# A change to a kernel

A Trainium2 kernel in Tile. Each change is traced through the code before it is run; then its result is given, and at the end why.

## The inputs

From the reference program:

~~~python
D_MODEL = 1024
BATCH = 1
SEQ = 128
DEPTH = 2
DEC_BATCH = 1
DEC_SEQ = 512
PAST_LEN = 128
GRID_W = 64
HEAD_DIM = 64
D_SSM = D_MODEL // 2
SSM_GROUP_CH = 16
SSM_GROUPS = D_SSM // SSM_GROUP_CH
SSM_STATE = 64
N_HEADS_WIN = D_MODEL // (2 * HEAD_DIM)
N_KV_WIN = N_HEADS_WIN // 4
GRP_WIN = N_HEADS_WIN // N_KV_WIN
N_HEADS_GLB = D_MODEL // (2 * HEAD_DIM)
N_KV_GLB = N_HEADS_GLB // 4
GRP_GLB = N_HEADS_GLB // N_KV_GLB
D_WIN = N_HEADS_WIN * HEAD_DIM
D_KV_WIN = N_KV_WIN * HEAD_DIM
D_GLB = N_HEADS_GLB * HEAD_DIM
D_KV_GLB = N_KV_GLB * HEAD_DIM
WINDOW = 128
WIN_BLK = 128
N_SUB = 1 + 2 * WINDOW // WIN_BLK
Q_BLK = 128
ROPE_BASE = 10000.0
D_FF = 4 * D_MODEL
LN_EPS = 1e-5
RMS_EPS = 1e-6
ATTN_SCALE = HEAD_DIM ** -0.5
DEEPNORM_ALPHA = (2.0 * DEPTH) ** 0.25
DEEPNORM_BETA = (8.0 * DEPTH) ** -0.25
NEG_INF = -1e30
IN_SIZES = (D_SSM, D_WIN, D_KV_WIN, D_KV_WIN, D_GLB, D_KV_GLB, D_KV_GLB, D_MODEL, D_MODEL, D_MODEL)
N_IN = sum(IN_SIZES)
~~~

The reference program's inputs, by name, type and shape:

~~~text
x_prompt: float32 [1, 128, 1024]
x_sample: float32 [1, 512, 1024]
state_ssm: float32 [1, 2, 2, 2, 32, 64]
cache_k_win: float32 [1, 2, 128, 2, 64]
cache_v_win: float32 [1, 2, 128, 2, 64]
cache_k_glb: float32 [1, 2, 128, 2, 64]
cache_v_glb: float32 [1, 2, 128, 2, 64]
c: float32 [1, 1024]
c_ctx: float32 [1024]
w_mod: float32 [2, 1024, 6144]
b_mod: float32 [2, 6144]
w_in: float32 [2, 1024, 5120]
ssm_lam_re: float32 [2, 2, 32, 64]
ssm_lam_im: float32 [2, 2, 32, 64]
ssm_log_step: float32 [2, 2, 32]
ssm_b_re: float32 [2, 2, 32, 64, 16]
ssm_b_im: float32 [2, 2, 32, 64, 16]
ssm_c_re: float32 [2, 2, 32, 16, 64]
ssm_c_im: float32 [2, 2, 32, 16, 64]
ssm_d: float32 [2, 512]
w_glu: float32 [2, 512, 512]
sink_win: float32 [2, 8]
q_norm_glb: float32 [2, 64]
k_norm_glb: float32 [2, 64]
w_br_ssm: float32 [2, 512, 1024]
w_br_win: float32 [2, 512, 1024]
w_br_glb: float32 [2, 512, 1024]
w_out: float32 [2, 1024, 1024]
ln1_g: float32 [2, 1024]
ln1_b: float32 [2, 1024]
w_up: float32 [2, 1024, 4096]
w_down: float32 [2, 4096, 1024]
ln2_g: float32 [2, 1024]
ln2_b: float32 [2, 1024]
~~~

## The kernel

This version passes the check below. Parts that the changes do not touch are left out, as marked.

~~~python
import concourse.bass as bass
import concourse.tile as tile
from concourse import mybir
F32 = mybir.dt.float32
F32R = mybir.dt.float32r
BF = mybir.dt.bfloat16
I32 = mybir.dt.int32
AF = mybir.ActivationFunctionType
ALU = mybir.AluOpType
AX = mybir.AxisListType
PSUM = bass.MemoryType.PSUM
DRAM = bass.MemoryType.DRAM
DEPTH = 2
NT = 5
D = 1024
NCH = 84
ALPHA = (2.0 * DEPTH) ** 0.25
LN_EPS = 1e-5
RMS_EPS = 1e-6
SCALE = 64 ** -0.5
WBUFS = 4
AHEAD = ((0, 1, 4, 2, 4, 1), (1, 0, 1, 2, 4, 1))
UA = 3
PREP = (0, 8, 0, 8)
AFF = 0
SPLITS = ((0, 3), (3, 5))
def net(tc, I, O, depth=DEPTH, dbg=None):
    nc = tc.nc
    V, S, G, T, SY = nc.vector, nc.scalar, nc.gpsimd, nc.tensor, nc.sync
    dbg = dbg or {}
    def ap(t, off, dims):
        return bass.AP(tensor=t.tensor, offset=t.offset + off, ap=[list(d) for d in dims])
    def bc(t, off, n):
        return ap(t, off, [[0, 128], [1, n]])
    def dump(name, t):
        if name in dbg:
            SY.dma_start(dbg[name], t)
    base = tc.alloc_tile_pool(name="base", bufs=1, reuse_waits="tile")
    dram = tc.alloc_tile_pool(name="dram", bufs=1, space=DRAM)
    ps = tc.alloc_tile_pool(name="ps", bufs=1, space=PSUM)
    def bank(tag, bufs):
        return ps.tile([128, 512], F32, name="p_" + tag, tag=tag, bufs=bufs)
    mlp = [False]
    turn = [0]
    def pg():
        turn[0] += 1
        return psc() if mlp[0] and turn[0] % 5 in (1, 3, 4) else bank("g", 2)
    def psc():
        return bank("sc", 3)
    def ppt():
        return bank("pt", 2)
    def ppv():
        return bank("pv", 1)
    late = []
    def const(name, shape, later=False):
        t = base.tile(shape, F32, name=name)
        if later:
            late.append((t, name))
        else:
            SY.dma_start(t, I[name])
        return t
    ident = const("ident", [128, 128])
    condT = const("condT", [128, 8, 2])
    bmodT = base.tile([128, 6, 8], F32, name="bmodT")
    lnT = const("lnT", [128, DEPTH, 4, 8], True)
    rope = const("rope", [128, 4, 3, 32], True)
    identb = base.tile([128, 128], BF, name="identb")
    V.tensor_copy(identb, ident)
    maskb = base.tile([128, 384], BF, name="maskb")
    mh = base.tile([128, 8], F32, name="mh")
    V.memset(mh, -0.5)
    scond = base.tile([128, 8, 32], F32, name="scond")
    V.memset(scond, 0.0)
    S.activation(scond[:, :, 0:2], condT, AF.Silu)
    modc = [base.tile([128, 6, 8, 2], F32, name="modc")] * depth
    affA = [base.tile([128, 2, 8, 2], F32, name="affA")] * depth
    affB = [base.tile([128, 2, 8, 2], F32, name="affB")] * depth
    x_d = dram.tile([640, D], F32, name="x_d")
    g_d = [dram.tile([4, D], F32, name=f"g_d{l}") for l in range(depth)]
    u_d = [dram.tile([4, 128, 8, NCH], F32, name=f"u_d{l}") for l in range(depth)]
    y_d = [dram.tile([512, 8, NCH], F32, name=f"y_d{l}") for l in range(depth)]
    q_d = [dram.tile([NT, 128, 512], F32, name=f"q_d{l}") for l in range(depth)]
    s_d = [dram.tile([2, 8, 128, NT * 128], F32, name=f"s_d{l}") for l in range(depth)]
    inop_d = [dram.tile([8, 128, 1024], F32, name=f"inop_d{l}") for l in range(depth)]
    ctab_d = [dram.tile([8, 128, 1024], F32, name=f"ctab_d{l}") for l in range(depth)]
    kk_d = [dram.tile([32, 16, 240], F32, name=f"kk_d{l}") for l in range(depth)]
    mg_d = [dram.tile([128, 32, 128], F32, name=f"mg_d{l}") for l in range(depth)]
    lam8 = [base.tile([128, 2, 2, 32], F32, name="lam8")] * depth
    wp = tc.alloc_tile_pool(name="wp", bufs=1, reuse_waits="tile")
    cnt = {"w": 0, "h": 0}
    def raw_tile(src):
        raw = wp.tile([128, 1024], F32, name="raw", tag="raw", bufs=4)
        SY.dma_start(raw, src)
        return raw
    def split(hi, lo, src, half=False):
        if half:
            S.activation(hi, src, AF.Copy, scale=0.5)
            V.scalar_tensor_tensor(lo, src, 0.5, hi, op0=ALU.mult, op1=ALU.subtract)
        else:
            S.activation(hi, src, AF.Copy)
            V.tensor_tensor(lo, src, hi, op=ALU.subtract)
    def wtile(src, K, slot=None):
        raw = raw_tile(src)
        out = []
        for i in range(2):
            if slot is not None:
                hi, lo = slot(), slot()
            else:
                hi = wp.tile([128, 512], F32R, name="whi", tag="whi", bufs=WBUFS)
                lo = wp.tile([128, 512], F32R, name="wlo", tag="wlo", bufs=WBUFS)
# ... lines 111 to 115 left out
    def cols(ws, a, b):
        return [(x_[:, a:b], y_[:, a:b]) for x_, y_ in ws]
    def tok(a, t0, t1):
        if not isinstance(a, tuple):
            return a[:, t0:t1, :]
        i = 0 if t0 < SPLITS[0][1] else 1
        return a[i][:, t0 - SPLITS[i][0]:t1 - SPLITS[i][0], :]
    def mm_fm(out, ws, acts, t0, t1, ks=None, first=True, last=True):
        n = len(acts)
        for k in ks or range(n):
            ah, al = acts[k]
            wh, wl = ws[k]
            T.matmul(out, wh, tok(ah, t0, t1), start=(first and k == 0), stop=False)
            T.matmul(out, wh, tok(al, t0, t1), start=False, stop=False)
            T.matmul(out, wl, tok(ah, t0, t1), start=False, stop=(last and k == n - 1))
    def mm_tm(out, ws, acts, t, first=True, last=True):
        n = len(acts)
        for k in range(n):
            ah, al = acts[k]
            wh, wl = ws[k]
            ah, al = (tok(z, t, t + 1)[:, 0] for z in (ah, al))
            T.matmul(out, ah, wh, start=(first and k == 0), stop=False)
            T.matmul(out, ah, wl, start=False, stop=False)
            T.matmul(out, al, wh, start=False, stop=(last and k == n - 1))
    def mods_steps(l, rounds, tmp, tmp2=None, acc=False):
        if rounds[0] == 0:
            SY.dma_start(bmodT, I["bmodT"][:, l])
        for r in rounds:
# ... lines 144 to 165 left out
            for q in range(4):
                vec = 2 * r + q // 2
                if vec in (2, 5):
                    P = slice(32 * q, 32 * q + 2)
# ... lines 170 to 175 left out
    def affine(l, w):
        sh, sc = (0, 1) if w == 0 else (3, 4)
        A, B = affA[l][:, w], affB[l][:, w]
        V.tensor_scalar(A, modc[l][:, sc], 1.0, None, op0=ALU.add)
        if w == 0 and l == 0:
            V.tensor_copy(B, modc[l][:, sh])
            return
        g, b = (lnT[:, l - 1, 2], lnT[:, l - 1, 3]) if w == 0 else (lnT[:, l, 0], lnT[:, l, 1])
        V.tensor_tensor(B, A, b.unsqueeze(2).to_broadcast([128, 8, 2]), op=ALU.mult)
        V.tensor_tensor(B, B, modc[l][:, sh], op=ALU.add)
        V.tensor_tensor(A, A, g.unsqueeze(2).to_broadcast([128, 8, 2]), op=ALU.mult)
    def new_h():
        return tuple(tuple(wp.tile([128, 8, t1 - t0, 128], F32R, name=n + str(i), tag=n + str(i), bufs=1)
                           for i, (t0, t1) in enumerate(SPLITS)) for n in ("hh", "hl"))
    def build_h(l, w, h, t, src, tp):
        hh, hl = h
        c = 0 if t == 0 else 1
        for half in range(2):
# ... lines 194 to 197 left out
            hf = tp.tile([128, 4, 128], F32, name="hf", tag="hf", bufs=2)
# ... lines 199 to 205 left out
            i = 0 if t < SPLITS[0][1] else 1
            ks, ti = slice(half * 4, half * 4 + 4), t - SPLITS[i][0]
            split(hh[i][:, ks, ti], hl[i][:, ks, ti], hf)
    def hacts(h):
        return [tuple(tuple(z[:, k] for z in p) for p in h) for k in range(8)]
    def ln_stat(st):
        mv = wp.tile([128, 2], F32, name="mv", tag="mv", bufs=3)
        V.bn_aggr(mv, st)
        ve = wp.tile([128, 3], F32, name="ve", tag="ve", bufs=3)
        V.tensor_scalar(mv[:, 1:2], mv[:, 1:2], LN_EPS, None, op0=ALU.add)
        V.tensor_copy(ve[:, 0:1], mv[:, 0:1])
        G.tensor_tensor(ve[:, 1:2], mv[:, 1:2], mh[:, 0:1], op=ALU.pow)
        return ve
    def ln_tile(z, st):
        ve = ln_stat(st)
        V.scalar_tensor_tensor(ve[:, 2:3], ve[:, 0:1], -1.0, ve[:, 1:2], op0=ALU.mult, op1=ALU.mult)
        S.activation(z, z, AF.Identity, scale=ve[:, 1:2], bias=ve[:, 2:3])
    def s5_prep(l, pp, after=None, use=None):
        pq = ppt
        def t32(name, n=1):
            return pp.tile([128, 32] if n == 1 else [128, n, 32], F32, name=f"{name}_{l}")
        lre, lim, lst = t32("lre"), t32("lim"), t32("lst")
        if after is not None:
            for z in (lre, lim, lst):
                G.tensor_copy(z[:, 0:1], after)
# ... lines 231 to 234 left out
        def tt(o, a, b, op):
            V.tensor_tensor(o, a, b, op=op)
        def ts(o, a, s1, s2, o0, o1=None):
            if o1 is None:
                V.tensor_scalar(o, a, s1, None, op0=o0)
            else:
                V.tensor_scalar(o, a, s1, s2, op0=o0, op1=o1)
        MAGIC = 12582912.0
        def poly(o, r, cs):
            ts(o, r, cs[0], cs[1], ALU.mult, ALU.add)
            for c in cs[2:]:
                tt(o, o, r, ALU.mult)
                ts(o, o, c, None, ALU.add)
        tmp = [t32(f"tmp{i}") for i in range(4)]
        ti = pp.tile([128, 32], I32, name=f"ti_{l}")
        def expm1(o, x, plus1=False):
            k, r, p2, q = tmp
            ts(k, x, 1.4426950408889634, MAGIC, ALU.mult, ALU.add)
# ... lines 253 to 269 left out
        step, xr, th, E, cm1, sn = (t32(n) for n in ("step", "xr", "th", "E", "cm1", "sn"))
        expm1(step, lst, plus1=True)
        tt(xr, lre, step, ALU.mult)
        tt(th, lim, step, ALU.mult)
# ... lines 274 to 293 left out
        Pw = pp.tile([128, 2, 9, 32], F32, name=f"Pw_{l}")
# ... lines 295 to 304 left out
        big = [pp.tile([128, 4, 32], F32, name=f"big{i}_{l}") for i in range(2)]
# ... lines 306 to 333 left out
        ec = pp.tile([128, 2, 8, 32], F32, name=f"ec_{l}")
        ei = pp.tile([128, 2, 8, 32], F32, name=f"ei_{l}")
# ... lines 336 to 339 left out
        dP = pp.tile([128, 8], F32, name=f"dP_{l}")
        SY.dma_start(dP, I["ssm_d"][:, l])
        delta = pp.tile([128, 16], F32, name=f"delta_{l}")
        SY.dma_start(delta, I["delta"])
        KK = pp.tile([128, 8, 144], F32, name=f"KK_{l}")
        yield
        for b in range(8):
            gs = slice(4 * b, 4 * b + 4)
            def pt(name, shape, bufs=1):
                return pp.tile(shape, F32, name=name, tag=f"{name}_{l}", bufs=bufs)
# ... lines 350 to 361 left out
            def vw(t, r_):
                return t[:, r_].unsqueeze(2).to_broadcast([128, 4, 8, 16])
            def ew(t, r_):
                return t[:, r_, :, gs].rearrange("p t g -> p g t").unsqueeze(3).to_broadcast([128, 4, 8, 16])
            def row():
                r = pp.tile([128, D], F32, name="prow", tag="row", bufs=3 if l else 6)
                return r.rearrange("p (r q t o) -> p r q t o", r=2, q=4, t=8)
# ... lines 369 to 375 left out
            PE_ = V if l else G
# ... lines 377 to 396 left out
            for r_ in range(2):
# ... lines 398 to 403 left out
                S.activation(io[:, r_], p.rearrange("p (a b) -> p a b", a=4), AF.Copy)
            if use is not None:
                use[0](b, io)
            else:
# ... lines 408 to 414 left out
    def phase_a(l, h):
        if l == 0:
            pp0 = tc.alloc_tile_pool(name="prep", bufs=1, side="right", reuse_waits="tile")
            s5_use = []
            prep = s5_prep(0, pp0, use=s5_use)
        qp = tc.alloc_tile_pool(name=f"qp{l}", bufs=1, reuse_waits="tile")
        def f10(name):
            return qp.tile([128, 4 * 8 * NCH], F32, name=name, tag="F10", bufs=2)
        if l == 0:
            xin = tc.alloc_tile_pool(name="xin", bufs=1, reuse_waits="tile")
            SY.dma_start(bmodT, I["bmodT"][:, 0])
            xt = xin.tile([128, NT, D], F32, name="xt")
            sel = xin.tile([128, 2], F32, name="sel")
            V.reduce_sum(sel, ident.rearrange("p (q z) -> p z q", q=4)[:, 0:2], axis=AX.X)
            h = new_h()
            H = hacts(h)
            ua, uz = [psc() for _ in range(UA)], [pg() for _ in range((UA + 1) // 2)]
            uacc = [(ua[f], uz[f // 2][:, f % 2 * 256:]) for f in range(UA)]
            def mods0(g_):
# ... lines 434 to 440 left out
                mrow = xin.tile([128, 512], F32, name="mtmp", tag="mtmp", bufs=1)
                S.activation(mrow, p, AF.Copy)
                pc = ppv()
                for b in range(4):
                    T.matmul(pc[:, 2 * b:2 * b + 2], mrow[:, b * 128:(b + 1) * 128], sel, start=True, stop=True)
                fs = slice(2 * g_, 2 * g_ + 2)
                V.tensor_tensor(modc[0][:, 0:2, fs], pc[:, 0:8].rearrange("p (v b c) -> p v b c", v=2, b=2),
                                bmodT[:, 0:2, fs].unsqueeze(3).to_broadcast([128, 2, 2, 2]), op=ALU.add)
# ... lines 449 to 456 left out
            uw = [wtile(I["w_u"][0, f], 8, lambda: xin.tile([128, 512], F32R, name="uw", tag="uw", bufs=4 * UA)) for f in range(UA)]
            for g_ in range(4):
                if g_ < 3:
                    mods0(g_ + 1)
                for k in range(2 * g_, 2 * g_ + 2):
                    hf = xin.tile([128, NT, 128], F32, name="hf", tag="hf", bufs=2)
# ... lines 463 to 479 left out
            mf = xin.tile([128, 384], F32, name="mf")
            SY.dma_start(mf, I["maskf"])
            V.tensor_copy(maskb, mf)
            xin.release()
        if l > 0:
            prep = iter(())
            H, uacc = hacts(h), []
        k0p = tc.alloc_tile_pool(name=f"k0{l}", bufs=1, reuse_waits="tile")
        sp = tc.alloc_tile_pool(name=f"sp{l}", bufs=1, reuse_waits="tile")
        st = sp.tile([128, NCH, 2, 32], F32, name="st")
        segs = ((0, 18), (18, 84))
        ubs = {}
        def load_u(b):
            ub = ubuf()[:, 0:8 * NCH].rearrange("p (a b) -> p a b", a=8)
            SY.dma_start(ub, u_d[l][b])
            return ub
        def ubuf():
            return sp.tile([128, 704], F32, name="ub", tag="ub", bufs=2)
        def s5_in(b, io):
            if b % 2 == 0:
                ubs[0] = load_u(b // 2)
            ub = ubs[0]
            for r_ in range(2):
                p = psc()
                for q in range(4):
                    T.matmul(p[:, q * NCH:(q + 1) * NCH], io[:, r_, q], ub[:, (b % 2) * 4 + q], start=True, stop=True)
                v = p[:, :4 * NCH].rearrange("p (g c) -> p c g", g=4)
                S.activation(st[0:64, 1:NCH, r_, 4 * b:4 * b + 4], v[0:64, 0:NCH - 1], AF.Copy)
                for a, e in segs:
                    V.tensor_copy(st[64:128, a + 1:e, r_, 4 * b:4 * b + 4], v[64:128, e - 1:a:-1])
# ... lines 510 to 512 left out
        for ft in range(4):
            ws = wtile(I["w_u"][l, ft], 8) if ft >= len(uacc) else None
            us = uall[:, ft]
            for c in (0, 17, 83):
                n = 2 if c == 17 else 1
                G.memset(us[:, :, c:c + n], 0.0)
            for i, (t0, t1) in enumerate(SPLITS):
                n = (t1 - t0) * 128
                p = uacc[ft][i] if ws is None else pg()
                if ws is not None:
                    mm_fm(p[:, :n], ws, H, t0, t1)
                v = p[:, :n].rearrange("p (c j) -> p j c", j=8)
# ... lines 525 to 533 left out
            for _ in range(PREP[ft]):
                next(prep, None)
        mlp[0] = False
        dump("u", u_d[l])
        def s5_states():
            for b in range(8) if l > 0 else ():
                io = sp.tile([128, 2, 4, 128], F32, name="tab", tag="tab", bufs=3)
# ... lines 541 to 545 left out
            M = sp.tile([128, 4, 2, 32], F32, name="l16")
# ... lines 547 to 554 left out
            def pairs(src, dst):
                for e, k, n in ((V, 0, 10), (G, 10, 10), (V, 20, 10), (V, 30, 11)):
                    x_, o = (st[:, c + 2 * k:c + 2 * (k + n) - 1:2] for c in (src, dst))
                    tm = ubuf()[:, 0:64 * n].rearrange("p (n a b) -> p n a b", a=2, b=32)
                    for xv, lv in ((x_, L0), (x_[:, :, ::-1], L1)):
                        e.tensor_tensor(tm, xv, lv.unsqueeze(1).to_broadcast([128, n, 2, 32]), op=ALU.mult)
                        e.tensor_tensor(o, o, tm, op=ALU.add)
            pairs(2, 3)
            SY.dma_start(st[:, 19], I["state0"][:, l])
            for s in range(31):
                a = sp.tile([128, 2, 2, 32], F32, name="sa", tag="sa", bufs=1)
                c = sp.tile([128, 2, 2, 32], F32, name="sb", tag="sb", bufs=1)
                ns = 2 if s < 8 else 1
                cur = 2 * s + (1 if ns == 2 else 19)
                def at(i):
                    return st[:, i:i + 1] if ns == 1 else st[:, i:i + 19:18]
                def lb(t):
                    return t.unsqueeze(1).to_broadcast([128, ns, 2, 32])
# ... lines 573 to 577 left out
            fin = sp.tile([128, 2, 2, 32], F32, name="fin", tag="sa", bufs=1)[:, 0].rearrange("p a b -> p (a b)")
# ... lines 579 to 589 left out
        qn = qp.tile([128, 2, 64], F32, name="qn")
        SY.dma_start(qn[:, 0], bc(I["q_norm_glb"], l * 64, 64))
        SY.dma_start(qn[:, 1], bc(I["k_norm_glb"], l * 64, 64))
        rq = qp.tile([128, 4, 2, 2, 32], F32, name="rq")
# ... lines 594 to 597 left out
        ssq = qp.tile([128, NT, 8], F32, name="ssq")
        kf, vf = [None, None], [None, None]
        def rope_apply(out, src, n, t, e, tab=None):
            C, S_ = (rope[:, t - 1, 0:1].unsqueeze(1), rope[:, t - 1, 1:3].unsqueeze(1)) if tab is None else \
                (tab[:, t - 1, 0].unsqueeze(1), tab[:, t - 1, 1].unsqueeze(1))
            tmp = ttmp()
            a, b_ = (z.rearrange("p h (a b) -> p h a b", a=2) for z in (tmp[:, 0:n], tmp[:, n:2 * n]))
            sv = src.rearrange("p h (a b) -> p h a b", a=2)
            V.tensor_tensor(a, sv, C.to_broadcast([128, n, 2, 32]), op=ALU.mult)
            V.tensor_tensor(b_, sv[:, :, ::-1, :], S_.to_broadcast([128, n, 2, 32]), op=ALU.mult)
            e.tensor_tensor(out, tmp[:, 0:n], tmp[:, n:2 * n], op=ALU.add)
        RE = (G if l == 0 else V, V)
        def ttmp():
            return qp.tile([128, 8, 64], F32, name="rt", tag="rt", bufs=2)
        def chunk(name, i):
            return wtile(I[name][l, 2 * i], 4) + wtile(I[name][l, 2 * i + 1], 4)
        def kv_gemm(i, side=iter(())):
            ws = chunk("w_kv", i)
            kp_ = (k0p, qp)[i]
            kf[i] = kp_.tile([128, NT, 2, 64], F32, name=f"kf{i}")
            vf[i] = kp_.tile([128, NT, 2, 64], F32, name=f"vf{i}")
            ksq = qp.tile([128, NT, 2], F32, name="ksq", tag="ksq", bufs=1)
# ... lines 620 to 629 left out
            if i == 1:
                kv = kf[i].rearrange("p t h d -> p (t h) d")
                r = ksq.rearrange("p t h -> p (t h)")
                V.tensor_scalar(r, r, 1.0 / 64, RMS_EPS, op0=ALU.mult, op1=ALU.add)
                G.tensor_tensor(r, r, mh[:, 0:1].to_broadcast([128, 2 * NT]), op=ALU.pow)
                V.tensor_tensor(kv, kv, r.unsqueeze(2).to_broadcast([128, 2 * NT, 64]), op=ALU.mult)
                V.tensor_tensor(kv, kv, qn[:, 1:2].to_broadcast([128, 2 * NT, 64]), op=ALU.mult)
            ta, tb = (z.rearrange("p (t h) (a b) -> p t h a b", t=4, a=2) for z in (ttmp(), ttmp()))
            kv = kf[i][:, 1:5].rearrange("p t h (a b) -> p t h a b", a=2)
            for h_ in range(2):
                V.tensor_tensor(ta[:, :, h_], kv[:, :, h_], rope[:, :, 0:1].to_broadcast([128, 4, 2, 32]), op=ALU.mult)
                V.tensor_tensor(tb[:, :, h_], kv[:, :, h_, ::-1], rope[:, :, 1:3], op=ALU.mult)
            V.tensor_tensor(kv, ta, tb, op=ALU.add)
            SY.dma_start(O["kw" if i == 0 else "kg"][l], kf[i][:, 0].rearrange("p h d -> p (h d)"))
            SY.dma_start(O["vw" if i == 0 else "vg"][l], vf[i][:, 0].rearrange("p h d -> p (h d)"))
        def q_gemm(i, dst, side=iter(()), cs=(0, 1)):
            for c in cs:
                ws = chunk("w_q", 2 * i + c)
                for t in range(NT):
                    p = pg()
                    mm_tm(p[:, 0:256], ws, H, t)
                    next(side, None)
                    qv = p[:, 0:256].rearrange("p (h d) -> p h d", h=4)
                    if i == 0:
                        o = dst[:, t * 512 + c * 256:t * 512 + c * 256 + 256].rearrange("p (h d) -> p h d", h=4)
                        if t == 0:
                            S.activation(o, qv, AF.Copy)
                        else:
                            rope_apply(o, qv, 4, t, RE[0])
                    else:
                        o = ttmp()
                        for j in range(4):
                            S.activation(o[:, 4 + j], qv[:, j], AF.Square, accum_out=ssq[:, t, 4 * c + j:4 * c + j + 1])
                        o = o[:, 0:4]
                        if t == 0:
                            V.tensor_tensor(o, qv, qn[:, 0:1].to_broadcast([128, 4, 64]), op=ALU.mult)
                        else:
                            rope_apply(o, qv, 4, t, RE[1], rq)
                        SY.dma_start(q_d[l][t, :, c * 256:(c + 1) * 256], o)
            if i == 1 and cs[-1] == 1:
                V.tensor_scalar(ssq, ssq, 1.0 / 64, RMS_EPS, op0=ALU.mult, op1=ALU.add)
                sv = ssq.rearrange("p a b -> p (a b)")
                G.tensor_tensor(sv, sv, mh[:, 0:1].to_broadcast([128, NT * 8]), op=ALU.pow)
        def gate(i, ft, out_fn, side=iter(())):
            ws = wtile(I["w_gate"][l, i * 8 + ft], 8)
            for t0, t1 in SPLITS:
                p = pg()
                n = (t1 - t0) * 128
                mm_fm(p[:, :n], ws, H, t0, t1)
                next(side, None)
                S.activation(out_fn(t0, t1), p[:, :n].rearrange("p (t n) -> p t n", n=128), AF.Tanh, scale=0.5)
        def gates_ahead(i, fts):
            for ft in fts:
                ws = wtile(I["w_gate"][l, i * 8 + ft], 8)
                for t0, t1 in SPLITS:
                    p = pg()
                    n = (t1 - t0) * 128
                    mm_fm(p[:, :n], ws, H, t0, t1)
                    z = qp.tile([128, 384], F32, name="gt", tag="gt", bufs=1)[:, 0:n]
                    S.activation(z, p[:, :n], AF.Tanh, scale=0.5)
                    SY.dma_start(s_d[l][i, ft, :, t0 * 128:t1 * 128], z)
                    yield
        qw = f10("qw")
        kv_gemm(0, prep)
        q_gemm(0, qw, prep)
        dump("qw", qw[:, 0:2560])
        for _ in prep:
            pass
        kv_gemm(1)
        if l == 0:
            pp0.release()
        if l == 0:
            fin = s5_states()
        nsink = qp.tile([128, 2, 8], F32, name="nsink")
        SY.dma_start(nsink[:, 0], bc(I["sink_win"], l * 8, 8))
        V.tensor_scalar(nsink[:, 1], nsink[:, 0], -1.0, None, op0=ALU.mult)
        def keys(i):
            KH = atp[0].tile([128, 2, 768], F32R, name="KH", tag="KH", bufs=1)
            KL = atp[0].tile([128, 2, 768], F32R, name="KL", tag="KL", bufs=1)
            VV = atp[0].tile([128, 6, 2, 128], F32R, name="VV", tag="VV", bufs=1)
            cc = atp[0].tile([128, 640 if i else 512], F32, name="P", tag="P", bufs=4)[:, 0:256].rearrange("p (a b) -> p a b", a=4)
            ck, cv = cc[:, 0:2], cc[:, 2:4]
            SY.dma_start(ck, I["cache"][l, 2 * i])
            SY.dma_start(cv, I["cache"][l, 2 * i + 1])
            KHv, KLv = (z.rearrange("p v (b n) -> p v b n", b=6) for z in (KH, KL))
            for its, dst in (([(0, b) for b in range(1, 5)], lambda z: z[:, 0, 1:5]),
                             ([(1, b) for b in range(1, 5)], lambda z: z[:, 1, 1:5]),
                             ([(v, b) for v in range(2) for b in (0, 5)], lambda z: z[:, :, 0:6:5])):
                p = ppt()
                for j, (v, b) in enumerate(its):
                    for w in range(2):
                        T.matmul(p[64 * w:64 * w + 64, j * 128:(j + 1) * 128], (ck if b == 5 else kf[i][:, b])[:, v], ident, start=True, stop=True)
                h_, l_ = dst(KHv), dst(KLv)
                pv = p.rearrange("p (b n) -> p b n", b=4) if len(h_.shape) == 3 else p.rearrange("p (v b n) -> p v b n", v=2, b=2)
                split(h_, l_, pv)
            split(VV[:, 0:5, :, 0:64], VV[:, 0:5, :, 64:128], vf[i])
            split(VV[:, 5, :, 0:64], VV[:, 5, :, 64:128], cv)
            return KH, KL, VV
        def queries(qt):
            qs = atp[0].tile([128, 8, 128], F32R, name="qs", tag="qs", bufs=2)
            p = ppt()
            for j in range(4):
                T.transpose(p[:, j * 128:(j + 1) * 128], qt[:, j * 128:(j + 1) * 128], ident)
            pv = p.rearrange("p (j n) -> p j n", j=4)
            S.activation(qs[0:64, 0::2], pv[0:64], AF.Copy, scale=SCALE)
            S.activation(qs[64:128, 1::2], pv[64:128], AF.Copy, scale=SCALE)
            V.scalar_tensor_tensor(qs[64:128, 0::2], pv[0:64], SCALE, qs[0:64, 0::2], op0=ALU.mult, op1=ALU.subtract)
            V.scalar_tensor_tensor(qs[0:64, 1::2], pv[64:128], SCALE, qs[64:128, 1::2], op0=ALU.mult, op1=ALU.subtract)
            return qs
        def attend(i, t, qs, KH, KL, VV, y):
            if t == 0:
                blks = (0,)
            elif i == 0:
                blks = tuple(b for b in (t - 1, t, t + 1) if 1 <= b <= 4) + (5,)
            else:
                blks = (1, 2, 3, 4, 5)
            runs = []
            n1 = 4 if len(blks) < 5 else 3
            for b in blks[:n1]:
                if runs and runs[-1][-1] == b - 1:
                    runs[-1].append(b)
                else:
                    runs.append([b])
            nb = len(blks)
            order = blks
            stat = atp[0].tile([128, 4, 8], F32, name="stat", tag="stat", bufs=2)
            ng, sm, sx, rs = (stat[:, j] for j in range(4))
            for v in range(2):
                po = ppv()
                for pr in range(2):
                    h0 = 4 * v + 2 * pr
                    hs = slice(h0, h0 + 2)
                    part = atp[0].tile([128, 2, 2], F32, name="part", tag="part", bufs=4)
                    pp = [psc(), psc()]
                    p5 = psc() if nb > 4 else None
                    n4 = 128 * min(nb, n1)
                    Ps = [atp[0].tile([128, 640 if i else 512], F32, name="P", tag="P", bufs=4) for _ in range(2)]
                    for z_ in range(2):
                        hd = h0 + z_
                        o = 0
                        for r in runs:
                            n = 128 * len(r)
                            c0 = 128 * r[0]
                            oo = pp[z_][:, o:o + n]
                            msk = i == 0 and t > 0 and r[0] < 5
                            T.matmul(oo, qs[:, hd], KH[:, v, c0:c0 + n], start=True, stop=False)
                            T.matmul(oo, qs[:, hd], KL[:, v, c0:c0 + n], start=False, stop=not msk)
                            if msk:
                                nm = 128 * sum(b < 5 for b in r)
                                m0 = 128 * (r[0] - t + 1)
                                T.matmul(oo[:, 0:nm], identb, maskb[:, m0:m0 + nm], start=False, stop=True)
                            o += n
                        if p5 is not None:
                            o5 = p5[:, 256 * z_:256 * z_ + 256]
                            T.matmul(o5, qs[:, hd], KH[:, v, 512:768], start=True, stop=False)
                            T.matmul(o5, qs[:, hd], KL[:, v, 512:768], start=False, stop=True)
                        V.reduce_max(part[:, 0, z_:z_ + 1], pp[z_][:, 0:n4], axis=AX.X, negate=True)
                    n0 = part[:, 0]
                    if i == 0:
                        V.tensor_tensor(ng[:, hs], n0, nsink[:, 1, hs], op=ALU.min)
                    else:
                        if p5 is not None:
                            V.reduce_max(part[:, 1], p5.rearrange("p (z n) -> p z n", z=2), axis=AX.X, negate=True)
                            V.tensor_tensor(n0, n0, part[:, 1], op=ALU.min)
                        V.tensor_tensor(ng[:, hs], n0, ssq[:, t, hs], op=ALU.mult)
                    for z_ in range(2):
                        oh = slice(h0 + z_, h0 + z_ + 1)
                        sc_ = ssq[:, t, oh] if i else 1.0
                        S.activation(Ps[z_][:, 0:n4], pp[z_][:, 0:n4], AF.Exp, scale=sc_, bias=ng[:, oh], accum_out=sm[:, oh])
                        if p5 is not None:
                            S.activation(Ps[z_][:, 384:640], p5[:, 256 * z_:256 * z_ + 256], AF.Exp, scale=sc_, bias=ng[:, oh], accum_out=sx[:, oh])
                    for z0 in range(0, nb, 2):
                        zs = range(z0, min(z0 + 2, nb))
                        n = 256 * len(zs)
                        p = ppt()
                        for z in zs:
                            for z_ in range(2):
                                T.transpose(p[:, (2 * (z - z0) + z_) * 128:(2 * (z - z0) + z_ + 1) * 128], Ps[z_][:, z * 128:(z + 1) * 128], ident)
                        ph = atp[0].tile([128, 512], F32R, name="ph", tag="ph", bufs=3)
                        pl = atp[0].tile([128, 512], F32R, name="pl", tag="pl", bufs=2)
                        split(ph[:, 0:n], pl[:, 0:n], p[:, 0:n])
                        for z in zs:
                            zc = slice(256 * (z - z0), 256 * (z - z0) + 256)
                            oo = po[:, 256 * pr:256 * pr + 256]
                            T.matmul(oo, VV[:, order[z], v], ph[:, zc], start=(z == 0), stop=False)
                            T.matmul(oo, VV[:, order[z], v], pl[:, zc], start=False, stop=(z == nb - 1))
                pz = po.rearrange("p (r z n) -> p r z n", r=2, z=2)
                yv = y[:, t, 2 * v:2 * v + 2]
                yt = atp[0].tile([128, 2, 128], F32, name="yt", tag="yt", bufs=2 if i else 1)
                S.activation(yt[0:64], pz[64:128, :, 0], AF.Copy)
                S.activation(yt[64:128], pz[0:64, :, 1], AF.Copy)
                V.tensor_tensor(yv[0:64], pz[0:64, :, 0], yt[0:64], op=ALU.add)
                V.tensor_tensor(yv[64:128], pz[64:128, :, 1], yt[64:128], op=ALU.add)
            if nb > 4:
                V.tensor_tensor(sm, sm, sx, op=ALU.add)
            if i == 0:
                V.tensor_tensor(sx, nsink[:, 0], ng, op=ALU.add)
                S.activation(sx, sx, AF.Exp)
                V.tensor_tensor(sm, sm, sx, op=ALU.add)
            V.reciprocal(rs, sm)
            rx = atp[0].tile([128, 640 if i else 512], F32, name="P", tag="P", bufs=4)[:, 0:512].rearrange("p (a b) -> p a b", a=8)
            S.activation(rx, rs.unsqueeze(2).to_broadcast([128, 8, 64]), AF.Copy)
            p = ppt()
            for j in range(4):
                T.transpose(p[:, j * 128:(j + 1) * 128], rx[:, 2 * j:2 * j + 2].rearrange("p a b -> p (a b)"), ident)
            V.tensor_tensor(y[:, t], y[:, t], p.rearrange("p (j n) -> p j n", j=4), op=ALU.mult)
        def qtile(i, t):
            if i == 0:
                return queries(qw[:, t * 512:(t + 1) * 512])
            qt = ttmp().rearrange("p a b -> p (a b)")
            SY.dma_start(qt, q_d[l][t])
            return queries(qt)
        def attend_all(i, K, y):
            qs = qtile(i, 0)
            for t in range(NT):
                nxt = qtile(i, t + 1) if t + 1 < NT else None
                attend(i, t, qs, *K, y)
                qs = nxt
        atp = [tc.alloc_tile_pool(name=f"atw{l}", bufs=1, side="right", reuse_waits="tile")]
        yw = qw[:, 0:2560].rearrange("p (t f n) -> p t f n", t=NT, f=4)
        attend_all(0, keys(0), yw)
        dump("yw", qw[:, 0:2560])
        ga = gates_ahead(1, range(sum(AHEAD[l][:4])))
        def fill(n):
            for _ in range(2 * n):
                next(ga, None)
        for c in range(2):
            fill(AHEAD[l][c])
            q_gemm(1, None, cs=(c,))
        fill(AHEAD[l][2])
        ysl = f10("ys").rearrange("p (g c) -> p g c", c=NCH)
        for b in range(8):
            if b % 2 == 0:
                ub = load_u(b // 2)
                if b > 0:
                    fill(1)
            mg = sp.tile([128, 4, 128], F32, name="mg", bufs=2)
            SY.dma_start(mg, mg_d[l][:, 4 * b:4 * b + 4])
            ct = sp.tile([128, 2, 4, 128], F32, name="tab", tag="tab", bufs=3)
            SY.dma_start(ct, ctab_d[l][b])
            p = pg()
            for q in range(4):
                o = p[:, q * NCH:(q + 1) * NCH]
                g_ = 4 * b + q
                T.matmul(o, mg[:, q], ub[:, (b % 2) * 4 + q], start=True, stop=False)
                for r_ in range(2):
                    T.matmul(o, ct[:, r_, q], st[:, :, r_, g_], start=False, stop=(r_ == 1))
            S.activation(ysl[:, 4 * b:4 * b + 4], p[:, :4 * NCH].rearrange("p (g c) -> p g c", g=4), AF.Copy)
            if b in (5, 7):
                g0 = 16 * (b == 7)
                for t in range(8):
                    SY.dma_start(ap(y_d[l], g0 * 16 * 8 * NCH + t * NCH, [[8 * NCH, 16], [128 * NCH, 16], [1, NCH]]),
                                 ysl[16 * t:16 * t + 16, g0:g0 + 16])
        fp = ppv()
        T.matmul(fp[0:64, 0:128], fin, ident, start=True, stop=True)
        fo = sp.tile([128, 1024], F32, name="fo", tag="tab", bufs=3)[0:64, 0:128]
        S.activation(fo, fp[0:64, 0:128], AF.Copy)
        for d in range(2):
            SY.dma_start(O["ssm"][l, d], fo[:, 64 * d:64 * d + 64])
        yT = f10("yT").rearrange("p (f t c) -> p f t c", f=4, t=8)
        SY.dma_start(yT, ap(y_d[l], 0, [[8 * NCH, 128], [128 * 8 * NCH, 4], [NCH, 8], [1, NCH]]))
        atp[0].release()
        sp.release()
        k0p.release()
        bp = tc.alloc_tile_pool(name=f"bp{l}", bufs=1, side="right", reuse_waits="tile")
        mt = bp.tile([128, 8, 640], F32, name="mt")
        mtv = mt.rearrange("p f (t n) -> p f t n", n=128)
        def t640(name):
            return bp.tile([128, NT, 128], F32, name=name, tag="t640", bufs=2)
        def new_act():
            a = bp.tile([128, NT, 128], F32R, name="act", tag="act", bufs=8)
            b = bp.tile([128, NT, 128], F32R, name="act", tag="act", bufs=8)
            return a, b
        def y_views(ft):
            v = yT[:, ft].rearrange("p t c -> p c t")
            return ((slice(0, 1), v[:, 1:17]), (slice(1, 5), v[:, 19:83]))
        def split_y(half):
            acts = []
            for ft in range(4):
                a, b = new_act()
                for ts_, v in y_views(ft):
                    av, bv = (z[:, ts_, :].rearrange("p a (c t) -> p (a c) t", t=8) for z in (a, b))
                    split(av, bv, v, half)
                acts.append((a, b))
            return acts
        def branch(i, acts, last=None, side=iter(()), ready={}):
            for i2 in range(4):
                ws = wtile(I["w_br"][l, i, i2], 4)
                for f in range(2):
                    ft = 2 * i2 + f
                    pre = i == 1 or ft in ready
                    sg = mtv[:, ft] if i == 1 else ready[ft] if pre else t640("sg")
                    if i == 0 and ft < sum(AHEAD[l][4:]):
                        SY.dma_start(sg.rearrange("p t n -> p (t n)"), s_d[l][0, ft])
                    elif not pre:
                        gate(i, ft, lambda t0, t1: sg[:, t0:t1])
                    for t0, t1 in SPLITS:
                        p = pg()
                        n = (t1 - t0) * 128
                        mm_fm(p[:, :n], cols(ws, f * 128, f * 128 + 128), acts, t0, t1)
                        next(side, None)
                        V.scalar_tensor_tensor(sg[:, t0:t1], sg[:, t0:t1], 1.0, p[:, :n].rearrange("p (t n) -> p t n", n=128), op0=ALU.add, op1=ALU.mult)
                    if i != 1:
                        G.tensor_tensor(mtv[:, ft], sg, mtv[:, ft], op=ALU.add)
                    if last is not None:
                        last(ft)
        def split_att(y):
            acts = []
            for ft in range(4):
                a, b = new_act()
                split(a, b, y[:, :, ft])
                acts.append((a, b))
            return acts
        aw = split_att(yw)
        atp[0] = tc.alloc_tile_pool(name=f"atg{l}", bufs=1, reuse_waits="tile")
# ... lines 945 to 948 left out
        mods = mods_steps(0, (1, 2), lambda: bp.tile([128, 512], F32, name="mtmp", tag="mtmp", bufs=1),
                          lambda: t640("br").rearrange("p t n -> p (t n)")[:, 0:512], acc=True) if l == 0 else iter(())
        n1 = sum(AHEAD[l][:4])
        for ft in range(n1):
# ... lines 953 to 957 left out
        dump("yT", yT)
        ya = split_y(False)
        for _ in gates_ahead(0, range(AHEAD[l][4])):
            pass
# ... lines 962 to 973 left out
        dump("ya", yT)
        ya = split_y(True)
        for _ in gates_ahead(0, range(AHEAD[l][4], sum(AHEAD[l][4:]))):
            pass
# ... lines 978 to 989 left out
        def msplit(ft):
            if not m:
                m.extend(new_h())
            for i, (t0, t1) in enumerate(SPLITS):
                split(m[0][i][:, ft], m[1][i][:, ft], mtv[:, ft, t0:t1], True)
        branch(2, split_att(yg), last=msplit, ready=ready)
        dump("m", mt)
# ... lines 997 to 1000 left out
    def phase_b(l, M):
        mp = tc.alloc_tile_pool(name=f"mp{l}", bufs=1, reuse_waits="tile")
        mlp[0] = True
        def rows(*srcs, scale=None):
            r = mp.tile([128, 2, D], F32, name="rows", tag="rows", bufs=1)
            for i, (src, off) in enumerate(srcs):
                SY.dma_start(r[:, i], bc(src, off, D))
            if scale is not None:
                S.activation(r, r, AF.Copy, scale=scale)
            return r[:, 0], r[:, 1]
        def slot():
            return mp.tile([128, NT, 128], F32R, name="ff", tag="ff", bufs=16).rearrange("p t n -> p (t n)")[:, 0:512]
        def late_row(src, off):
            r = [mp.tile([128, 512], F32, name="lrow", tag="lrow", bufs=4) for _ in range(2)]
            for i, z in enumerate(r):
                SY.dma_start(z, bc(src, off + 512 * i, 512))
                S.activation(z, z, AF.Copy, scale=ALPHA)
            return r
        def wout(c, kk, slot=None):
            return wtile(I["w_out"][l, 4 * c + kk], 2, slot)
        def kouter(pairs, acts):
            banks = [pg() for _ in range(NT)]
            n = len(acts)
            for kk in range(n // 2):
                ws = pairs(kk)
                for j in range(2):
                    k = 2 * kk + j
                    (wh, wl), (ah, al) = ws[j], acts[k]
                    for t in range(NT):
                        a_, b_ = (tok(z, t, t + 1)[:, 0] for z in (ah, al))
                        T.matmul(banks[t], a_, wh, start=(k == 0), stop=False)
                        T.matmul(banks[t], a_, wl, start=False, stop=False)
                        T.matmul(banks[t], b_, wh, start=False, stop=(k == n - 1))
            return banks
        ob = kouter(lambda kk: wout(0, kk), M)
        x = mp.tile([128, NT, D], F32, name="x")
        acc = mp.tile([128, NT, D], F32, name="acc")
# ... lines 1038 to 1044 left out
        RES = (V, V, G, G)
        def residual(t, c):
            if l > 0:
                cs = slice(c * 256, (c + 1) * 256)
                for r, op in ((rg_, ALU.mult), (rb_, ALU.add)):
                    RES[c].tensor_tensor(x[:, t, cs], x[:, t, cs], r[c // 2][:, c % 2 * 256:c % 2 * 256 + 256], op=op)
        st = [mp.tile([128, 4, 6], F32, name=f"bst{t}") for t in range(NT)]
        def gated(z, p, g, t, cs, e, tmp):
            V.tensor_tensor(tmp[:, t, cs], p, g[0 if t == 0 else 1][:, cs], op=ALU.mult)
            e.tensor_tensor(z[:, t, cs], z[:, t, cs], tmp[:, t, cs], op=ALU.add)
        def stats(z, t, c):
            V.bn_stats(st[t][:, c], z[:, t, c * 256:(c + 1) * 256])
        def out_part(t, c2, p, e):
            gated(x, p, g1, t, slice(c2 * 512, c2 * 512 + 512), e, acc)
            for c in (2 * c2, 2 * c2 + 1):
                stats(x, t, c)
# ... lines 1061 to 1069 left out
        for t in range(NT):
# ... lines 1071 to 1073 left out
            ln_tile(x[:, t], st[t])
            if h is None:
                h = new_h()
            build_h(l, 1, h, t, x[:, t], mp)
        h2 = hacts(h)
        nxt = []
        if l + 1 < depth:
            nxt = [mods_steps(l + 1, range(3), lambda: mp.tile([128, 512], F32, name="mtmp", tag="mtmp", bufs=1),
                              lambda: mp.tile([128, 4, 128], F32, name="hf", tag="hf", bufs=2).rearrange("p a b -> p (a b)")), s5_prep(l + 1, mp, x[:, NT - 1, D - 1:D])]
        calls = [0]
        def ahead():
            calls[0] += 1
            if nxt:
                it = nxt[calls[0] % len(nxt)]
                if next(it, it) is it:
                    nxt.remove(it)
        def up(e):
            ff = []
            for f in range(4):
# ... lines 1093 to 1095 left out
                a = mp.tile([128, NT, 128], F32R, name="ff", tag="ff", bufs=16)
                b = mp.tile([128, NT, 128], F32R, name="ff", tag="ff", bufs=16)
                for t0, t1 in SPLITS:
# ... lines 1099 to 1101 left out
                    r = mp.tile([128, 384], F32, name="rl", tag="rl", bufs=2)
# ... lines 1103 to 1108 left out
        def down_ws(e, c, kk, slot=None):
            return wtile(I["w_down"][l, e * 4 + 2 * c + kk], 2, slot)
        def down(e, ff):
            for c in range(2):
                def pairs(kk):
                    ws = down_ws(e, c, kk)
                    ahead()
                    return ws
                cs = slice(c * 512, (c + 1) * 512)
                for t, p in enumerate(kouter(pairs, ff)):
                    if e == 0:
# ... lines 1120 to 1126 left out
        for t in range(NT):
            for cs in (slice(0, 512), slice(512, 1024)):
                G.tensor_tensor(x[:, t, cs], x[:, t, cs], rg_[:, cs], op=ALU.mult)
                G.tensor_tensor(x[:, t, cs], x[:, t, cs], rb_[:, cs], op=ALU.add)
        for e in range(1, 8):
            if e == 7:
                g2 = rows(*((g_d[l], (2 + c) * D) for c in range(2)))
                for t in range(NT):
                    for cs in (slice(0, 512), slice(512, 1024)):
                        G.tensor_tensor(acc[:, t, cs], acc[:, t, cs], g2[0 if t == 0 else 1][:, cs], op=ALU.mult)
                        G.tensor_tensor(acc[:, t, cs], acc[:, t, cs], x[:, t, cs], op=ALU.add)
# ... lines 1138 to 1147 left out
        def slot2():
            if not spare:
                r = mp.tile([128, D], F32R, name="rw", tag="row", bufs=3)
                spare.extend((r[:, 0:512], r[:, 512:1024]))
            return spare.pop(0)
        ws = [sum([down_ws(7, c, kk, ((None, slot2 if l + 1 < depth else None), (slot, slot))[c][kk]) for kk in range(2)], []) for c in range(2)]
        hn = None
        if l + 1 == depth:
            rr = mp.tile([128, 2, D], F32, name="rr")
# ... lines 1157 to 1159 left out
        for t in range(NT):
            for c in range(2):
                p = pg()
                mm_tm(p, ws[c], ff, t)
                gated(acc, p, g2, t, slice(c * 512, c * 512 + 512), V if c else G, x)
                for c4 in (2 * c, 2 * c + 1):
                    stats(acc, t, c4)
            if l + 1 < depth:
                ln_tile(acc[:, t], st[t])
                if hn is None:
                    hn = new_h()
                build_h(l + 1, 0, hn, t, acc[:, t], mp)
                SY.dma_start(x_d[t * 128:(t + 1) * 128, :], acc[:, t])
            else:
                ve = ln_stat(st[t])
                o = O["xp"] if t == 0 else O["xs"][(t - 1) * 128:t * 128, :]
                for cs in (slice(0, 512), slice(512, 1024)):
                    z = acc[:, t, cs]
                    if cs.start and t < NT - 1:
# ... lines 1179 to 1190 left out
    for l in range(depth):
        M = phase_a(l, h)
# ... lines 1193 to 1195 left out
def pack(inp):
    import numpy as np
    def tiles_ft(w, c0, c1):
        a = w[:, :, c0:c1]
        L, K, n = a.shape
        a = a.reshape(L, K // 128, 128, n // 128, 128).transpose(0, 3, 2, 1, 4)
        return np.ascontiguousarray(a).reshape(L, n // 128, 128, K)
    def tiles_k4(w, c0, c1):
        a = w[:, :, c0:c1]
        L, K, n = a.shape
        a = a.reshape(L, K // 512, 4, 128, n // 256, 256).transpose(0, 4, 1, 3, 2, 5)
        return np.ascontiguousarray(a).reshape(L, (n // 256) * (K // 512), 128, 1024)
    f = np.float32
    A = {}
# ... lines 1210 to 1252 left out
_OUTS = [("xp", (128, 1024)), ("xs", (512, 1024)), ("ssm", (2, 2, 64, 64)),
         ("kw", (2, 128, 128)), ("vw", (2, 128, 128)), ("kg", (2, 128, 128)), ("vg", (2, 128, 128))]
def kernel(**inputs):
# ... lines 1256 to 1258 left out
    packed = pack({k: np.asarray(v) for k, v in inputs.items()})
    nc = bacc.Bacc("TRN2", target_bir_lowering=False, num_devices=1)
    arrays, I, O = {}, {}, {}
    for name, a in packed.items():
        arrays[f"in_{name}_dram"] = a
        I[name] = nc.dram_tensor(f"in_{name}_dram", a.shape, mybir.dt.from_np(a.dtype), kind="ExternalInput").ap()
    for i, (name, shape) in enumerate(_OUTS):
        O[name] = nc.dram_tensor(f"out_{i}_dram", shape, F32, kind="ExternalOutput").ap()
    with tile.TileContext(nc, schedule_with_timeline_sim=True) as tc:
        net(tc, I, O)
    r = run_bass_kernel_spmd(nc, [arrays], core_ids=[0])
    o = [r.results[0][f"out_{i}_dram"] for i in range(len(_OUTS))]
    return (o[0].reshape(1, 128, 1024), o[1].reshape(1, 512, 1024), o[2].reshape(1, 2, 2, 2, 32, 64),
            *[a.reshape(1, 2, 128, 2, 64) for a in o[3:]])
~~~

## The check

Each version is built for the chip and then run in the instruction-level simulator with its race detector on. The run must end, and the outputs must be finite and agree with the reference within bounds. A version can fail by a data race, a semaphore race, a deadlock, NaN or inf, wrong values, a read of memory that it has not written, or a refusal by the build. The simulator fills memory that was never written with NaN and refuses most reads of bytes that still belong to an earlier tile. Tile gives a tile its slot at its first write; tiles of one tag take their slots in the order in which the code first writes them, while other ready work may be reordered; a deadlock over slots is found when the kernel is built. The race detector takes semaphore waits and drains, with what follows from them, as order. Queue order serves between TensorE's matmuls and transposes, except in the row-tile case below; on another engine it does not order a compute instruction's write after an earlier compute instruction's read, whatever the distance. It also counts as data races, when nothing orders them, two engines on one PSUM bank and 32-partition quadrant, reads included; two matmuls from different row tiles of one tiling mode into one bank and quadrant; and two Pool instructions in which different Q7 cores both read or both write the same 16 partitions, the cores being counted from each operand's start partition. A wait on an engine's compute instruction covers its earlier compute instructions. Most reads of SBUF or PSUM bytes last written under another tensor's name are refused, padding included.

## Change 1, to the kernel above

~~~diff
--- before.py
+++ after.py
@@ -772,17 +772,27 @@
                             c0 = 128 * r[0]
                             oo = pp[z_][:, o:o + n]
                             msk = i == 0 and t > 0 and r[0] < 5
-                            T.matmul(oo, qs[:, hd], KH[:, v, c0:c0 + n], start=True, stop=False)
-                            T.matmul(oo, qs[:, hd], KL[:, v, c0:c0 + n], start=False, stop=not msk)
+                            T.matmul(oo, qs[:, hd], KH[:, v, c0:c0 + n], start=(o == 0), stop=False)
                             if msk:
                                 nm = 128 * sum(b < 5 for b in r)
                                 m0 = 128 * (r[0] - t + 1)
-                                T.matmul(oo[:, 0:nm], identb, maskb[:, m0:m0 + nm], start=False, stop=True)
+                                T.matmul(oo[:, 0:nm], identb, maskb[:, m0:m0 + nm], start=False, stop=False)
                             o += n
                         if p5 is not None:
-                            o5 = p5[:, 256 * z_:256 * z_ + 256]
-                            T.matmul(o5, qs[:, hd], KH[:, v, 512:768], start=True, stop=False)
-                            T.matmul(o5, qs[:, hd], KL[:, v, 512:768], start=False, stop=True)
+                            T.matmul(p5[:, 256 * z_:256 * z_ + 256], qs[:, hd], KH[:, v, 512:768], start=(z_ == 0), stop=False)
+                    o = 0
+                    for r in runs:
+                        n = 128 * len(r)
+                        c0 = 128 * r[0]
+                        for z_ in range(2):
+                            zp = slice(64 * z_, 64 * z_ + 64)
+                            T.matmul(pp[z_][:, o:o + n], qs[zp, h0 + z_], KL[zp, v, c0:c0 + n], start=False, stop=(r is runs[-1]))
+                        o += n
+                    if p5 is not None:
+                        for z_ in range(2):
+                            zp = slice(64 * z_, 64 * z_ + 64)
+                            T.matmul(p5[:, 256 * z_:256 * z_ + 256], qs[zp, h0 + z_], KL[zp, v, 512:768], start=False, stop=(z_ == 1))
+                    for z_ in range(2):
                         V.reduce_max(part[:, 0, z_:z_ + 1], pp[z_][:, 0:n4], axis=AX.X, negate=True)
                     n0 = part[:, 0]
                     if i == 0:
~~~

### Trace

1. The diff is one hunk inside `attend`, with five parts.
- KH matmul into `pp[z_][:, o:o+n]` (tag "sc"): `start=True` becomes `start=(o == 0)`.
- The mask matmul now follows KH directly, with `stop=False`.
- KH matmul into `p5[:, 256*z_:256*z_+256]` (tag "sc"): `start=(z_ == 0)`.
- The KL matmuls into `pp` move to a new loop and shrink to 64 partitions: `qs[zp, h0 + z_]`, `KL[zp, v, ...]`, `zp = slice(64*z_, 64*z_+64)`.
- The KL matmuls into `p5` shrink the same way, back to back for z_ = 0, 1. `reduce_max` moves to a loop of its own.
No new tile or tag appears, and no space changes.

2. Does K=64 drop a needed term? In `queries`, `qs[0:64, 0::2]` takes the high part and `qs[64:128, 0::2]` the low part for even heads. For odd heads `qs[64:128, 1::2]` is high and `qs[0:64, 1::2]` is low. In `keys`, `p[64 * w:64 * w + 64, ...]` is written for w = 0, 1 from the same source, so KH and KL hold the same K^T on both halves. The old KL matmul gave (qhi + qlo)·Klo. `h0 = 4 * v + 2 * pr` is even, so z_=0 is an even head with zp = 0:64 (high), and z_=1 is an odd head with zp = 64:128 (high). The new matmul gives qhi·Klo. Only qlo·Klo is lost, a product of two rounding residues. The halves are chosen correctly.

3. Are the operands legal? `qs[zp, hd]` is [64, 128] F32R and `KL[zp, v, c0:c0+n]` is [64, n] F32R. Both start at the same partition, 0 or 64. The output is [128, n] fp32 with n ≤ 512, starting at PSUM partition 0. The Trainium skill, "TensorE: Matmul & The Clock Gate", states that the tile's row comes from where the two operands start in SBUF and its column from where the output starts. So z_=0 runs on row tile 0 and z_=1 on row tile 64, both 64×128. The bytes read were written under the names `qs` and `KL` by `queries` and `split(h_, l_, pv)`, on all 128 partitions.

4. Start flags on `pp`, window attention (i=0).
- t=0: blks (0,), runs [[0]], n=128, o=0, start set, no mask.
- t=1: blks (1,2,5), runs [[1,2],[5]]. Run one covers columns 0:256 with start set, then the mask. Run two covers 256:384 without start.
- t=2: blks (1,2,3,5), runs [[1,2,3],[5]], columns 0:384 and 384:512.
- t=3: blks (2,3,4,5), one run, n=512, c0=256, nm=384, m0=0.
- t=4: blks (3,4,5), one run, n=384, c0=384, nm=256, m0=0.
The Trainium skill, "PSUM — Partial Sum Buffer", states that a first matmul clears the written-bits of the whole bank on the quadrants it writes, and that a later matmul without the flag overwrites where the bit is clear. It allows this when the groups use disjoint columns and only the first matmul in that bank and quadrant carries the flag. Run one writes 128 partitions and clears all four quadrants. Run two finds clear bits, overwrites its own columns and sets them. No second start follows, so the late KL matmuls add on every column. With a second start, run one's bits would have been lost; `start=(o == 0)` closes that.

5. Start flags on `p5`. It exists when `nb > 4`, that is i=1, t=1..4, blks (1,2,3,4,5), n1=3, runs [[1,2,3]], n4=384. z_=0 writes columns 0:256 with start. The matmul into `pp[1]` between them goes to another bank. z_=1 writes 256:512 without start onto clear bits. Both KL matmuls then accumulate. The sums in `p5` are right if the writes land cleanly.

6. Row tiles on `pp`. The new loop issues `T.matmul(pp[0][:, o:o+n], qs[0:64, h0], ...)` and then `T.matmul(pp[1][:, o:o+n], qs[64:128, h0+1], ...)`. `pp = [psc(), psc()]` are two live tiles, each [128, 512] fp32, one full bank. For t=1, i=0 the order is bank A row 0, bank B row 64, bank A row 0, bank B row 64. Each bank sees one row tile of the 64-row mode. The earlier KH and mask matmuls into the same bank are full 128-row instructions of another tiling mode, where queue order serves. Across trips a slot may pass from a `pp[1]` to a `pp[0]`, since the tag has 3 slots and i=0 takes two a trip. The new tile's first write waits for release of the old one, which follows the `reduce_max` and `Exp` readers that waited on TensorE. That chain orders them.

7. Row tiles on `p5`. First trip with `p5`: layer 0, i=1, t=1, v=0, pr=0, h0=0. The loop issues
`T.matmul(p5[:, 0:256], qs[0:64, 0], KL[0:64, 0, 512:768], start=False, stop=False)` and then
`T.matmul(p5[:, 256:512], qs[64:128, 1], KL[64:128, 0, 512:768], start=False, stop=True)`.
`p5 = psc()` is a single tile, one bank. Both outputs cover partitions 0:128, all four quadrants. The row tiles are 0 and 64 of the same 64-row mode. The PSUM page states that different row tiles cannot use one bank at once, that software must synchronise them, and that this was measured to raise the collision error; disjoint columns do not help. Is there a wait between the two? They are neighbours on the TensorE queue with no instruction of another engine between them in the dataflow. The second reads `qs` and `KL`, written long before, and writes columns the first does not touch. Tile gives two TensorE instructions queue order only, and the check states that queue order does not serve across row tiles. Nothing printed orders the pair. It repeats for every v, pr and t=1..4, through the last trip (v=1, pr=1, h0=6, t=4), 16 times a layer. The call `attend_all(1, ...)` lies in lines left out, but `split_att(yg)` and the `i` branches show that global attention runs.

8. The moved `reduce_max(part[:, 0, z_:z_+1], pp[z_][:, 0:n4])` now comes after all KL matmuls in program order, so it reads finished scores: n4 = 128, 384, 512, 512, 384 for i=0, equal to the columns written in step 4. `reduce_max(part[:, 1], p5...)` follows both `p5` KL matmuls. VectorE reads `pp` while TensorE may still write `p5`, a different bank.

9. Slots. For i=1 `pp[0]`, `pp[1]` and `p5` are three tiles of tag "sc" with `bufs=3`. First writes come in the order pp[0], p5, pp[1], as before. All three are released after the `Exp` activations, which need no later trip's matmuls. No cycle forms.

10. Weighing. The numerics (step 2), the written-bits (steps 4, 5), the `pp` banks (step 6) and the slots (step 9) close. The fault of step 7 is present on every schedule, since no wait stands between the two `p5` KL matmuls. Window attention has no `p5` and should run clean first. The forecast is a data race, a PSUM bank conflict between row tiles 0 and 64 on `p5`, at the first global-attention tile with five blocks. The version passes only if the builder adds a wait for that pair; a build refusal of the 64-row F32R matmul is a smaller possibility.

Verdict before the run: it fails with a data race (chance of passing: 17 in 100).

### Result

The version failed with a data race.

~~~text
PsumBankConflict: PSUM bank conflict (core 0): PE WRITE(p_sc_4672) and the earlier PE WRITE(p_sc_4672) both use PSUM bank 1, partitions 0-31, and nothing orders them: the earlier instruction is PE instruction #2323 and engine PE is only synchronized with PE instructions through #2307. PSUM collision: two Tensor Engine matmuls from different row tiles (stationary operands at SBUF partitions 0 and 64, tiling mode 64x128) write the same PSUM bank quadrant (partitions 0-127 and 0-127) without ordering. The PE array runs different row tiles of one tiling mode concurrently; on trn2 this is NRT error 1004 (PSUM_COLLISION) at 4 or more fp32 columns per matmul and silently wrong sums at 1-2 columns.
Prior Instruction I-4681 :  PE Matmult out=[dt.float32@p_sc_4672_set:[[512, 128], [1, 256]]] in=[dt.float32r@KL_4474_set+512:[[1536, 64], [1, 256]], dt.float32r@qs_4531_set:[[1024, 64], [1, 128]]] start_tensor_calc=False stop_tensor_calc=False tile_size=(64, 128) tile_position=(0, 0) 
Current Instruction I-4682 :  PE Matmult out=[dt.float32@p_sc_4672_set+256:[[512, 128], [1, 256]]] in=[dt.float32r@KL_4474_set+98816:[[1536, 64], [1, 256]], dt.float32r@qs_4531_set+65664:[[1024, 64], [1, 128]]] start_tensor_calc=False stop_tensor_calc=True tile_size=(64, 128) tile_position=(64, 0)  update:S[PE_49]+=2
~~~

## Trying a fix

Step 7 found this. I-4681 is the z_=0 `p5` KL matmul, row tile 0, columns 0:256 of p_sc_4672; I-4682 is z_=1, row tile 64, offset 256. PE #2323 lies beyond the synchronized #2307. One operand pair at full height leaves only one row tile of the 64-row mode in the bank.

~~~diff
--- before.py
+++ after.py
@@ -791,5 +791,5 @@
                     if p5 is not None:
                         for z_ in range(2):
-                            zp = slice(64 * z_, 64 * z_ + 64)
+                            zp = slice(64 * z_, 128)
                             T.matmul(p5[:, 256 * z_:256 * z_ + 256], qs[zp, h0 + z_], KL[zp, v, 512:768], start=False, stop=(z_ == 1))
                     for z_ in range(2):
~~~

For z_=0 the slice is 0:128, the full array height; z_=1 keeps 64:128. The pair no longer uses two row tiles of one tiling mode, so queue order serves, as it already did between the full-height KH and row-64 KL matmuls on `pp[1]`. The z_=0 scores regain qlo·Klo, as before the change. No tile or bank is added. The remaining risk is a later fault that the stopped run hid. Chance of passing: 91 in 100.

The patched version passed the check.

The run passed, which confirms that full height for z_=0 removes the row-tile pair on `p5`; the patched version was not run on a chip. The patch cures the fault with no added wait. It gives up the 64-row KL matmul, and the dropping of qlo·Klo, for z_=0 on `p5` alone; z_=1 and both heads on `pp` keep them. The printed code shows no other place to mend.

## Why change 1 failed

The Trainium skill, "PSUM — Partial Sum Buffer", gives the rule: different row tiles may not use one bank at once, and software must order them. Before the change the `p5` KL matmuls read all 128 partitions of `qs` and `KL`, so queue order served. By that page a chip raises error 1004 from 4 fp32 columns up, and these matmuls write 256 (not run).

The trace in hindsight. Step 7 decided it, and the message's offsets confirm its v=0 and h0=0. Step 7 took the call `attend_all(1, ...)` from left-out lines, inferring it from `split_att(yg)`; the 256-column halves in the message bear that out. The result settles both doubts of step 10: the build accepts 64-row F32R matmuls, and it adds no wait for the pair. The patched version keeps the `pp` loop and both changed start flags, so steps 2, 4, 5 and 6 hold in the simulator. The trace named no second fault, and the passing run showed none.

To carry over. When a change cuts matmuls to fewer contraction rows starting at different partitions, such as 0 and 64, list the PSUM bank and the 32-partition quadrants each one writes. Two row tiles of one tiling mode must not write the same bank and quadrant without a wait or an explicit drain between them; separate banks, or one of the two matmuls back at full height as here, also serve. Disjoint columns of one tile do not separate them.
